# A change to a kernel

A Trainium2 kernel in raw Bass. Each change is traced through the code before it is run; then its result is given, and at the end why.

## The inputs

From the reference program:

~~~python
D_MODEL = 1024
BATCH = 1
SEQ = 256
DEPTH = 1
DEC_BATCH = 8
DEC_SEQ = 1
PAST_LEN = 2048
PAGE_SIZE = 128
HG_HEADS = 8
HG_KEY = 128
HG_VAL = D_MODEL // HG_HEADS
HG_KW = HG_HEADS * HG_KEY
HG_VW = HG_HEADS * HG_VAL
HG_CHUNK = 32
POOL_WINDOWS = (2, 4, 8, 16)
POOL_GROUPS = 4
POOL_W = D_MODEL
POOL_GW = POOL_W // POOL_GROUPS
POOL_BUF = 15
N_EXPERTS = 32
TOP_K = 4
D_FF = D_MODEL
SWIGLU_LIMIT = 7.0
SWIGLU_ALPHA = 1.702
MOE_BLOCK = 128
PLE_DIM = 256
EPS = 1e-6
IN_COLS = 2 * HG_KW + 2 * HG_VW + POOL_W + 2 * D_MODEL
kernel_name = "hgrn2_pool_gated_moe_ple_step"
_drawn_inputs = setup_inputs
def setup_inputs(seed: int = 0) -> dict:
    key = jax.random.key(seed)
    ks = iter(jax.random.split(key, 32))
    def nrm(shape, scale):
        return scale * jax.random.normal(next(ks), shape, jnp.float32)
    def gain(shape):
        return 1.0 + nrm(shape, 0.05)
    return {
        "x_prompt": nrm((BATCH, SEQ, D_MODEL), 1.0),
        "x_sample": nrm((DEC_BATCH, DEC_SEQ, D_MODEL), 1.0),
        "p_prompt": nrm((DEPTH, BATCH, SEQ, PLE_DIM), 1.0),
        "p_sample": nrm((DEPTH, DEC_BATCH, DEC_SEQ, PLE_DIM), 1.0),
        "state_hgrn": nrm((DEPTH, DEC_BATCH, HG_HEADS, HG_KEY, HG_VAL), 0.5),
        "state_pool": nrm((DEPTH, DEC_BATCH, POOL_BUF, POOL_W), 1.0),
        "g_mix": gain((DEPTH, D_MODEL)),
        "w_in": nrm((DEPTH, D_MODEL, IN_COLS), D_MODEL ** -0.5),
        "hg_lb_logits": nrm((DEPTH + 1, HG_KW), 0.1),
        "hg_norm": gain((DEPTH, HG_VAL)),
        "w_pool": nrm((DEPTH, POOL_GROUPS, POOL_GW, POOL_GW), POOL_GW ** -0.5),
        "pool_scale": gain((DEPTH, POOL_W)),
        "w_out": nrm((DEPTH, D_MODEL, D_MODEL), D_MODEL ** -0.5),
        "g_ffn": gain((DEPTH, D_MODEL)),
        "w_router": nrm((DEPTH, D_MODEL, N_EXPERTS), D_MODEL ** -0.5),
        "b_router": nrm((DEPTH, N_EXPERTS), 0.01),
        "w_gate": nrm((DEPTH, N_EXPERTS, D_MODEL, D_FF), D_MODEL ** -0.5),
        "b_gate": nrm((DEPTH, N_EXPERTS, D_FF), 0.01),
        "w_up": nrm((DEPTH, N_EXPERTS, D_MODEL, D_FF), D_MODEL ** -0.5),
        "b_up": nrm((DEPTH, N_EXPERTS, D_FF), 0.01),
        "w_down": nrm((DEPTH, N_EXPERTS, D_FF, D_MODEL), D_FF ** -0.5),
        "b_down": nrm((DEPTH, N_EXPERTS, D_MODEL), 0.01),
        "g_ple": gain((DEPTH, D_MODEL)),
        "w_ple_gate": nrm((DEPTH, D_MODEL, D_MODEL), D_MODEL ** -0.5),
        "w_ple_proj": nrm((DEPTH, PLE_DIM, D_MODEL), PLE_DIM ** -0.5),
        "g_final": gain((D_MODEL,)),
    }
def setup_inputs(seed=0):
    import zlib
    import numpy as np
    out = dict(_drawn_inputs(seed))
    spreads = {}
    factors = {'b_gate': 8.0, 'b_up': 8.0, 'b_down': 8.0, 'g_ple': 7.31}
    for name, (base, spread) in spreads.items():
        noise = np.random.default_rng([zlib.crc32(name.encode()), seed]).standard_normal(out[name].shape)
        drawn = base * np.exp(spread * noise) if base else spread * noise
        out[name] = __import__('jax').numpy.asarray(drawn.astype(out[name].dtype))
    for name, factor in factors.items():
        out[name] = (out[name] * factor).astype(out[name].dtype)
    return out
~~~

## The kernel

This version passes the check below. Parts that the changes do not touch are left out, as marked.

~~~python
from contextlib import ExitStack
import numpy as np
import concourse.bass as bass
from concourse import mybir
F32 = mybir.dt.float32
I32 = mybir.dt.int32
U32 = mybir.dt.uint32
ALU = mybir.AluOpType
ACT = mybir.ActivationFunctionType
AX_X = mybir.AxisListType.X
P = 128
D = 1024
SEQ = 256
NS = 8
T = SEQ + NS
TS = (P, P, NS)
NT = len(TS)
ORD = (2, 0, 1)
KD = D // P
# ... lines 20 to 23 left out
BUF = 15
NE = 32
TOPK = 4
CAP = 64
NBLK = -(-T // CAP)
NTAB = NBLK * NE + 2
LIMIT = 7.0
ALPHA = 1.702
EPS = 1e-6
FAR = 4096.0
HALF = 512
PLE = 256
GRAN = 2048
NGRAN = 3 * D * D // (P * GRAN)
RING = 16
PAIRS = NE // 2
PER = 2
# ... lines 41 to 45 left out
def bank_jobs():
    jobs = []
# ... lines 48 to 76 left out
        for half in range(2):
# ... lines 78 to 96 left out
    jobs.append((("lg",), 0, "v"))
    jobs.append((("rank",), 1, "v"))
    jobs.append((("count",), 2, "v"))
# ... lines 100 to 113 stand in the diff
          w_up, b_up, w_down, b_down, g_ple, w_ple_gate, w_ple_proj, g_final,
          y_prompt, y_sample, new_hgrn_prompt, new_pool_prompt, new_hgrn_sample, new_pool_sample):
    jobs = bank_jobs()
    order = {name: n for n, (name, _, _) in enumerate(jobs)}
    drainer = {name: e for name, _, e in jobs}
    drain_count, before = {}, {}
    seen, last = {"a": 0, "v": 0}, {}
    for name, bank, e in jobs:
        seen[e] += 1
        drain_count[name] = seen[e]
        before[name] = last.get(bank)
        last[bank] = name
    with ExitStack() as ctx:
        def sem(name):
            return ctx.enter_context(nc.semaphore(name))
        arena = ctx.enter_context(nc.sbuf_tensor("arena", [P, 53200], F32))
        bank = [ctx.enter_context(nc.psum_tensor(f"bank{n}", [P, HALF], F32)) for n in range(8)]
        at = [0]
        def take(floats):
            at[0] += floats
            assert at[0] <= 53200, at[0]
            return at[0] - floats
        def view(start, floats, rows=P):
            return arena[0:rows, start:start + floats]
        R = take(NGRAN * GRAN)
        X = take(3 * D)
        HT = take(KD * T)
        HG = take(5 * KD * T)
        V = take(3 * D)
        OG = take(3 * D)
        TMP = take(2 * HALF)
        G0 = take(D)
        G12 = take(2 * D)
        ident = view(take(P), P)
# ... lines 148 to 150 left out
        BAND = take(4 * (144 + P))
# ... lines 152 to 154 left out
        LB = take(8)
        lb = view(LB, 8)
        omlb = view(take(8), 8)
        lgin = view(OG, P)
# ... lines 159 to 164 stand in the diff
        fs = view(take(64), 64).rearrange("p (h b) -> p h b", h=H)
        ks = view(take(64), 64).rearrange("p (h b) -> p h b", h=H)
        ebl = view(take(64), 64).rearrange("p (h n) -> p h n", h=H)
        qk_s = view(take(64), 64).rearrange("p (h b) -> p h b", h=H)
        qk = view(take(8), 8, NS)
        def rows3(start):
            return view(start, 3 * D).rearrange("p (t d) -> p t d", t=3)
        def heads(start):
            return view(start, KD * T).rearrange("p (k t) -> p k t", k=KD)
        x = rows3(X)
        hT = heads(HT)
# ... lines 176 to 198 left out
        band0 = [view(BAND + g * 144, 144) for g in range(4)]
        band1 = [view(BAND + 4 * 144 + g * P, P) for g in range(4)]
# ... lines 201 to 207 stand in the diff
        y_sb = sig_sb = view(G12 + D, D)
        g_sb = actT = view(TMP, D)
        u_sb = act_sb = view(G0, D)
        comb = view(BAND, T)
# ... lines 212 to 228 left out
        ssum, rsum = small(1), small(1)
        wT = view(HG + 10240, T)
# ... lines 231 to 242 stand in the diff
        s_dve = sem("vector_step")
        s_act = sem("scalar_step")
# ... lines 245 to 248 left out
        ld = {n: sem(f"{n}_loaded") for n in names}
        s_rows = sem("normalised_rows_ready")
        s_sumsq = sem("squares_summed")
# ... lines 252 to 269 left out
        s_oh = sem("token_selectors_ready")
        s_ohw = sem("weighted_selectors_ready")
        s_used = sem("granule_used")
# ... lines 273 to 282 left out
        s_xe = sem("expert_input_ready")
        s_cT = sem("combine_matrix_in_psum")
        s_c = sem("combine_matrix_ready")
# ... lines 286 to 289 left out
        s_mix = sem("combined_rows_in_psum")
        s_free23, s_free45, s_free6 = (sem(f"banks_{n}_added_to_x") for n in ("23", "45", "6"))
        s_esel = sem("expert_selector_ready")
        s_h2s = sem("sample_rows_in_second_row_group")
# ... lines 294 to 301 stand in the diff
            ins.then_inc(filled, 1)
        def wait_filled(eng, name):
            eng.wait_ge(filled, order[name] + 1)
        def wait_drained(eng, name):
            eng.wait_ge(drained[drainer[name]], drain_count[name])
        def drain_done(ins, name):
            ins.then_inc(drained[drainer[name]], 1)
        def job_bank(name):
            return bank[jobs[order[name]][1]]
        def lanes(t):
            return slice(0, TS[t])
        def toks(t):
            return slice(t * P, t * P + TS[t])
        def halves(h):
            return slice(h * HALF, (h + 1) * HALF)
        def pieces(t):
            return range(2 if t < 2 else 4)
        def cols(t, n):
            return halves(n) if t < 2 else slice(n * 256, (n + 1) * 256)
        def piece(name):
            _, t, n = name
            return job_bank(name)[:, :] if t < 2 else job_bank(name)[32 * n:32 * n + NS, 0:256]
# ... lines 324 to 338 left out
        def _(sp):
# ... lines 340 to 349 left out
            ple = w_ple_gate[0].rearrange("(g j p) n -> g p j n", j=2, p=P)
            def load_experts(i, e):
                for n in range(PER):
                    for m in range(3):
                        for g in range(4):
                            for one in range(2):
                                at_ = 2 * NGRAN * n + 8 * m + 2 * g + one
                                sp.wait_ge(s_used, 2 * NGRAN * i + at_ + 1)
                                sp.dma_start(gran[at_ % RING], parts[m][e + 2 * n + one, g])\
                                  .then_inc(s_gr[at_ % RING], 16)
            def load_ple(blocks):
                used = NGRAN * NE * blocks + 1
# ... lines 362 to 372 stand in the diff
            for k in range(4):
                sp.dma_start(wout[:, 2 * k:2 * k + 2], w_out[0].rearrange("(k p) n -> p k n", p=P)[
                    :, 2 * k:2 * k + 2]).then_inc(ld["wout"], 16)
            sp.wait_ge(s_ust, 32)
            with sp.Fori(0, PAIRS // PER) as q:
# ... lines 378 to 390 stand in the diff
            def step(ins):
# ... lines 392 to 400 stand in the diff
            step(pool.memset(ones, 1.0))
            step(pool.memset(eps, EPS))
            pool.memset(stat, 0.0).then_inc(s_const, 1)
# ... lines 404 to 441 left out
            pool.tensor_tensor(qm, dm8.unsqueeze(1).to_broadcast([P, H, 8, 8]),
                               qh[:, :, SEQ:T].unsqueeze(3).to_broadcast([P, H, 8, 8]),
                               ALU.mult).then_inc(s_qm, 1)
# ... lines 445 to 451 stand in the diff
            pool.wait_ge(ld["hgn"], 16)
            wait_drained(pool, ("ga", 1, 1))
            for t in range(NT):
                o = og[lanes(t), t, :].rearrange("p (h v) -> p h v", h=H)
                pool.tensor_tensor(o, o, hgn[lanes(t)].unsqueeze(1).to_broadcast([TS[t], H, P]),
                                   ALU.mult).then_inc(s_ogp, 1)
            wait_drained(pool, ("o", 1, 1))
            wait_drained(pool, ("dS", 1, 1, 3))
            pool.dma_start(pscale_b, pool_scale.partition_broadcast(P)[:, 0, :]).then_inc(ld["pscale"], 16)
            pool.dma_start(bufrows, rows_of).then_inc(ld["bufrows"], 16)
            pool.dma_start(gffn_b, g_ffn.partition_broadcast(P)[:, 0, :]).then_inc(ld["gffn"], 16)
# ... lines 463 to 467 left out
            pool.dma_start(new_pool_sample[0, :, BUF - 1, :], u[0:NS, 2, :]).then_inc(s_ust, 16)
            pool.wait_ge(ld["pscale"], 16)
            wait_drained(pool, ("gb", 1, 1))
            for t in ORD:
                pool.tensor_tensor(gb[lanes(t), t, :], gb[lanes(t), t, :], pscale_b[lanes(t)],
                                   ALU.mult).then_inc(s_gbs, 1)
            wait_filled(pool, ("dT", KD - 1))
# ... lines 475 to 477 left out
            for r in range(4):
# ... lines 479 to 490 stand in the diff
                if before[name]:
                    wait_drained(pe, before[name])
            def turn_rows(tag, src, ready, n_used=0, tiles=range(NT)):
# ... lines 494 to 510 left out
            def wait_turned(tag, tiles=range(NT)):
                for t in tiles:
                    for half in range(2 if t < 2 else 1):
                        wait_drained(pe, (tag, t, half))
# ... lines 515 to 535 left out
            def sample_rows(kind, chunks):
# ... lines 537 to 542 left out
                for k in range(KD):
                    for j in range(4):
                        c, at_ = chunks[j // per], width * (j % per)
                        ins = pe.matmul(job_bank(name)[32 * j:32 * j + NS, 0:width], hT[:, k, toks(2)],
                                        w_slot[c % NSLOT][:, k, at_:at_ + width], start=(k == 0), stop=(k == KD - 1))
                        if k == KD - 1:
# ... lines 549 to 555 stand in the diff
                for h in range(H):
# ... lines 557 to 786 left out
            GATE, UP, AT, XG, Y, CT = bank[0:2], bank[2:4], bank[4:6], bank[6:8], bank[0:2], bank[7]
            def hp(one):
                return slice(CAP * one, CAP * one + CAP)
            def every_other(k):
                first = 2 * P * (k // 2) + k % 2
                return slice(first, first + 2 * P - 1, 2)
            def gather(ks, signal=None):
                for k in ks:
                    for t in range(2):
                        ins = pe.matmul(XG[k // 4][:, (k % 4) * P:(k % 4 + 1) * P], h2[:, t, every_other(k)], oh[:, t, :],
                                        start=(k % 4 == 0 and t == 0), stop=False, skip_group_check=True)
                        if signal and k % 4 == 0 and t == 0:
                            ins.then_inc(signal, 1)
            def gather_samples():
# ... lines 801 to 807 left out
            def turn_half(out, src, c):
                for j in range(4):
# ... lines 810 to 816 stand in the diff
                        turn, place = divmod(2 * NGRAN * n + 8 * m + 2 * g + one, RING)
                        pe.wait_ge(s_gr[place], i0 * (16 * 2 * NGRAN // RING) + 16 * (turn + 1))
                        yield gran[place]
                def products(m, out, src, first):
                    for g in range(4):
                        if m == 2 and g % 2 == 0:
                            pe.wait_ge(s_aTs, 2 * i + g // 2 + 1)
                        if m == 0 and g == 2:
                            pe.wait_ge(s_xe, 2 * i + 2)
                        w = list(granules(m, g))
                        for j in range(2):
                            k = 2 * g + j
                            for c in range(2):
                                for one in range(2):
                                    ins = pe.matmul(out[c][hp(one), :],
                                                    src[:, k * P + CAP * one:k * P + CAP * one + CAP],
                                                    w[one][:, j, halves(c)], start=(first and k == 0),
                                                    stop=(k == KD - 1))
                                    if m == 1 and k == 0 and c == 0 and one == 0:
# ... lines 836 to 841 stand in the diff
                pe.wait_ge(s_free23, i + 1)
                for r in range(4):
                    rows = slice(r * NE, (r + 1) * NE)
                    pe.matmul((GATE + UP)[r][:, :], esel[rows], bias_gu[rows], start=True, stop=False,
# ... lines 846 to 876 stand in the diff
            pe.wait_ge(s_h2s, 1)
            gather(range(4))
# ... lines 879 to 881 left out
            gather(range(6, KD))
            gather_samples()
# ... lines 884 to 910 stand in the diff
                wait_filled(act, name)
                drain_done(act.activation(dst, src, ACT.Copy), name)
            def turned(tag, dst, tiles=range(NT)):
                for t in tiles:
                    for half in range(2 if t < 2 else 1):
                        name = (tag, t, half)
                        if drainer[name] == "a":
                            turned_bank(name, dst, copy_out)
            chain = [0]
            def rms(s, n, done, lane=0):
                act.wait_ge(s_act, chain[0])
                act.activation(s, s, ACT.Sqrt, bias=eps[lane:lane + s.shape[0]], scale=1.0 / n).then_inc(done, 1)
            def sum_squares(src, dst, s):
                chain[0] += 1
                act.activation(dst, src, ACT.Square, accum_out=s).then_inc(s_act, 1)
            def squares(scratch, count, tiles=range(NT)):
                for t in tiles:
                    for tag in after_x[count]:
                        wait_drained(act, (tag, t, pieces(t)[-1]))
                    s = stat[lanes(t), 4 * count + t:4 * count + t + 1]
                    sum_squares(x[lanes(t), t, :], scratch[lanes(t)], s)
# ... lines 932 to 937 stand in the diff
            act.wait_ge(s_x, 48)
# ... lines 939 to 943 left out
            for h in range(H):
                wait_filled(act, ("f", h))
                drain_done(act.activation(fh[:, h, :], job_bank(("f", h))[:, 0:T], ACT.Sigmoid), ("f", h))
# ... lines 947 to 1019 left out
            for j in range(4):
                name = ("u", "s", j)
                wait_filled(act, name)
                dst = (u if j < 2 else gb)[0:NS, 2, halves(j % 2)]
# ... lines 1024 to 1032 left out
            act.activation(h2[32:32 + NS, 2, :], h2[0:NS, 2, :], ACT.Copy).then_inc(s_h2s, 1)
# ... lines 1034 to 1038 left out
            def rows_in(i, c):
                act.wait_ge(s_xg, 2 * i + c + 1)
                act.activation(xT_e[:, halves(c)], bank[6 + c][:, :], ACT.Copy).then_inc(s_xe, 1)
            copy_out(("wT",), wT, bank[3][:, 0:T])
# ... lines 1043 to 1081 stand in the diff
            def step(ins):
                chain[0] += 1
                ins.then_inc(s_dve, 1)
                dve.wait_ge(s_dve, chain[0])
            def copy_out(name, dst, src):
                wait_filled(dve, name)
                drain_done(dve.tensor_copy(dst, src), name)
            def turned(tag, dst, tiles=range(NT)):
                for t in tiles:
                    for half in range(2 if t < 2 else 1):
                        name = (tag, t, half)
                        if drainer[name] == "v":
                            turned_bank(name, dst, copy_out)
            def normalise(count, gain, dst, tiles=range(NT)):
                for t in tiles:
                    dve.wait_ge(s_sumsq, 3 * count + (ORD.index(t) if count == 1 else t) + 1)
                    s = stat[lanes(t), 4 * count + t:4 * count + t + 1]
                    step(dve.reciprocal(s, s))
                    dve.scalar_tensor_tensor(dst[lanes(t), t, :], x[lanes(t), t, :], s, gain[lanes(t)],
                                             ALU.mult, ALU.mult).then_inc(s_rows, 1)
            dve.wait_ge(s_const, 1)
            for g, w in enumerate(WINDOWS):
                dve.tensor_scalar(dw8[:, g, :], ident[0:NS, 0:NS], 1.0 / w - 1.0, None, ALU.mult)
            dve.wait_ge(ld["gmix"], 16)
# ... lines 1106 to 1111 stand in the diff
            dve.tensor_tensor(l0, l0, m, ALU.subtract)
            dve.tensor_tensor(l1, l1, m, ALU.subtract).then_inc(s_lb, 1)
# ... lines 1114 to 1276 left out
            def select_tokens(i):
                mine = slot_tab[:, :, bass.ds(2 * i, 2)].unsqueeze(3).to_broadcast([P, NT, 2, CAP])
                dve.tensor_tensor(by_expert(oh), slots, mine, ALU.is_equal).then_inc(s_oh, 1)
# ... lines 1280 to 1283 left out
            def select_experts(i):
                mine = eis[:, bass.ds(2 * i, 2)].unsqueeze(2).to_broadcast([P, 2, CAP])
                dve.tensor_copy(esel.rearrange("p (e c) -> p e c", e=2), mine).then_inc(s_esel, 1)
# ... lines 1287 to 1342 left out
            drain_done(dve.tensor_reduce(stat[0:8, 16:17], bank[2][0:8, 0:NE], AX_X, ALU.max), ("count",))
            wait_drained(dve, ("count",))
            dve.tensor_scalar(flag, stat[0:1, 16:17], CAP + 0.5, None, ALU.is_gt).then_inc(s_tab, 1)
            for t in range(2):
                add_to_x("bd", t)
            for half in range(2):
                name, xs = ("bd2", half), x[0:NS, 2, halves(half)]
                wait_filled(dve, name)
                drain_done(dve.tensor_tensor(xs, job_bank(name)[0:NS, :], xs, ALU.add), name)
            wait_drained(dve, name)
# ... lines 1353 to 1363 stand in the diff
                ins.then_inc(s_gclip, 1)
                dve.wait_ge(s_gsig, i + 1)
                dve.tensor_tensor(g_sb, g_sb, sig_sb, ALU.mult).then_inc(s_dloop, 1)
                dve.wait_ge(s_up, i + 1)
# ... lines 1368 to 1374 stand in the diff
                for c in range(2):
                    dve.wait_ge(s_aT, 2 * i + c + 1)
# ... lines 1377 to 1418 stand in the diff
_OUTS = [(1, SEQ, D), (NS, 1, D), (1, 1, H, P, P), (1, 1, BUF, D), (1, NS, H, P, P), (1, NS, BUF, D)]
def kernel(**inputs):
# ... lines 1421 to 1424 left out
    for name in _INS:
        a = np.ascontiguousarray(inputs[name])
        arrays[f"in_{name}_dram"] = a
        args.append(nc.dram_tensor(f"in_{name}_dram", a.shape, mybir.dt.from_np(a.dtype), kind="ExternalInput").ap())
    for i, shape in enumerate(_OUTS):
        args.append(nc.dram_tensor(f"out_{i}_dram", shape, F32, kind="ExternalOutput").ap())
# ... lines 1431 to 1433 left out
~~~

## The check

Each version is built for the chip and then run in the instruction-level simulator with its race detector on. The run must end, and the outputs must be finite and agree with the reference within bounds. A version can fail by a data race, a semaphore race, a deadlock, NaN or inf, wrong values, a read of memory that it has not written, or a refusal by the build. The simulator fills memory that was never written with NaN and refuses most reads of bytes that still belong to an earlier tile.

## Change 1, to the kernel above

~~~diff
--- before.py
+++ after.py
@@ -100,14 +100,14 @@
     jobs.append((("wT",), 3, "a"))
     jobs += [(("bd", t, half), (4, 5, 3, 0)[2 * t + half], "v") for t in range(2) for half in range(2)]
     jobs += [(("bd2", half), 1 + half, "v") for half in range(2)]
-    jobs += [(("pp", t, half), (0, 1, 2, 3)[2 * t + half], "a") for t in range(2) for half in range(2)]
-    jobs += [(("pp", 2, j), 4, "a") for j in range(4)]
-    for (t, half), n, e in zip(((0, 0), (0, 1), (1, 0), (1, 1), (2, 0)), (5, 6, 0, 1, 2), "avava"):
-        jobs.append((("h3T", t, half), n, e))
-    for t in range(2):
-        for half in range(2):
-            jobs.append((("pg", t, half), (3, 4, 5, 6)[2 * t + half], "a"))
-    jobs += [(("pg", 2, j), 0, "a") for j in range(4)]
+    for r in ("", "2"):
+        jobs += [(("pp" + r, t, half), 6 + half, "a") for t in range(2) for half in range(2)]
+        jobs += [(("pp" + r, 2, j), 6, "a") for j in range(4)]
+        jobs += [(("xT" + r, 0, 0), 7, "a"), (("xT" + r, 0, 1), 0, "v"), (("pg" + r, 0, 0), 2, "a")]
+        jobs += [(("xT" + r, 1, 0), 5, "a"), (("xT" + r, 1, 1), 6, "v"), (("xT" + r, 2, 0), 1, "v")]
+        jobs.append((("pg" + r, 0, 1), 3, "a"))
+        jobs += [(("pg" + r, 2, j), 4, "a") for j in range(4)]
+        jobs += [(("pg" + r, 1, 0), 7, "a"), (("pg" + r, 1, 1), 0, "a")]
     return jobs
 def build(nc, x_prompt, x_sample, p_prompt, p_sample, state_hgrn, state_pool, g_mix, w_in,
           hg_lb_logits, hg_norm, w_pool, pool_scale, w_out, g_ffn, w_router, b_router, w_gate, b_gate,
@@ -159,6 +159,8 @@
         lbt = view(take(32), 32)
         hgn = view(take(P), P)
         br_b = view(take(NE), NE)
+        gple = view(take(KD), KD)
+        power = view(take(1), 1)
         stat = view(take(32), 32)
         eps = view(take(1), 1)
         flag = view(take(1), 1, 1).bitcast(I32)
@@ -201,7 +203,7 @@
         h2 = rows3(OG)
         gran = [view(HG + (g - 8) * GRAN if 8 <= g < 12 else R + (g if g < 8 else g - 4) * GRAN, GRAN).rearrange(
             "p (j n) -> p j n", j=2) for g in range(RING)]
-        wproj = gran[4]
+        wproj = view(HG + 8192, 2048).rearrange("p (k n) -> p k n", k=2)
         bias_gu = view(V, HALF)
         bias_dd = view(V + HALF, HALF)
         xT_e = view(G12, D)
@@ -231,12 +233,13 @@
         assert small.at <= 2048
         ptok = view(BAND + T, 3 * PLE).rearrange("p (t d) -> p t d", t=3)
         pT = view(V + 2 * D, 2 * T).rearrange("p (k t) -> p k t", k=2)
-        pps = [view(HG + 8192, D), view(HG + 8192 + D, D), view(V + D, D)]
-        gple_b, gfin_b = gran[5][:, 0, :], gran[5][:, 1, :]
-        h3 = rows3(R + 12288)
-        pgs = rows3(R + 15360)
-        yout = rows3(R + 18432)
-        sq = view(R + 21504, D)
+        pps = rows3(R + 12288)
+        gfin_b = view(R + 10240, D)
+        xo = rows3(R + 16384)
+        xT = heads(R + 19456)
+        pgs = rows3(HG)
+        yout = rows3(HG + 3072)
+        sq = view(TMP, D)
         filled = sem("bank_filled")
         drained = {"a": sem("bank_drained_by_scalar"), "v": sem("bank_drained_by_vector")}
         s_pool = sem("pool_step")
@@ -294,8 +297,16 @@
         s_end = sem("experts_done")
         s_stst = sem("prompt_state_stored")
         s_dloop = sem("vector_step_in_expert")
+        s_x3 = sem("x_of_tile_has_all_experts")
+        s_sq3 = sem("squares_before_gate_summed")
+        s_r3 = sem("rms_before_gate_ready")
         s_xfin = sem("x_final")
+        s_sqf = sem("final_squares_summed")
+        s_fin = sem("final_rms_ready")
+        s_xog = sem("final_rows_times_gain")
         s_yout = sem("y_ready")
+        s_yout_a = sem("first_half_of_last_tile_ready")
+        s_kept = sem("old_pool_rows_stored")
         s_out = sem("outputs_stored")
         n_out = [0]
         def fill_done(ins, name):
@@ -362,11 +373,19 @@
                 for g in range(4):
                     sp.wait_ge(s_used, used + g)
                     sp.dma_start(gran[g], ple[g]).then_inc(ld["ple"], 16)
-                sp.wait_ge(s_used, used + 4)
-                sp.dma_start(wproj, w_ple_proj[0].rearrange("(k p) n -> p k n", p=P)).then_inc(ld["wproj"], 16)
                 sp.wait_ge(s_used, used + 5)
-                sp.dma_start(gple_b, g_ple.partition_broadcast(P)[:, 0, :]).then_inc(ld["gple"], 16)
                 sp.dma_start(gfin_b, g_final.partition_broadcast(P)).then_inc(ld["gfin"], 16)
+            def store_y(r):
+                for n, (dst, src) in enumerate(((y_prompt[0, toks(0), :], yout[:, 0, :]),
+                                                (y_sample[:, 0, :], yout[0:NS, 2, :]),
+                                                (y_prompt[0, toks(1), halves(0)], yout[:, 1, halves(0)]),
+                                                (y_prompt[0, toks(1), halves(1)], yout[:, 1, halves(1)]))):
+                    if n == 2:
+                        sp.wait_ge(s_yout_a, r + 1)
+                    else:
+                        sp.wait_ge(s_yout, 3 * r + (1, 2, 0, 3)[n])
+                    sp.dma_start(dst, src).then_inc(s_out, 16)
+                sp.wait_ge(s_out, 16 * (4 * r + 4))
             sp.dma_start(wpool, w_pool[0].rearrange("g (k p) n -> p g k n", p=P)).then_inc(ld["wpool"], 16)
             wait_filled(sp, ("o", 1, 1))
             sp.wait_ge(s_stst, 16)
@@ -378,13 +397,13 @@
                 load_experts(PER * q, 2 * PER * q)
             load_ple(1)
             more = sp.value_load(flag)
+            store_y(0)
             with sp.If(more > 0):
-                for n in ("ple", "wproj", "gple", "gfin"):
-                    sp.wait_ge(ld[n], 64 if n == "ple" else 16)
                 with sp.Fori(1, NBLK) as b:
                     with sp.Fori(0, PAIRS // PER) as q:
                         load_experts(b * PAIRS + PER * q, 2 * PER * q)
                 load_ple(NBLK)
+                store_y(1)
         @block.gpsimd
         def _(pool):
             chain = [0]
@@ -392,9 +411,6 @@
                 chain[0] += 1
                 ins.then_inc(s_pool, 1)
                 pool.wait_ge(s_pool, chain[0])
-            def store(dst, src):
-                pool.dma_start(dst, src).then_inc(s_out, 16)
-                n_out[0] += 1
             step(pool.memset(ident, 0.0))
             step(pool.affine_select(out=ident, in_=ident, compare_op=ALU.not_equal, fill=1.0, base=0,
                                     pattern=[[-1, P]], channel_multiplier=1))
@@ -445,7 +461,7 @@
             pool.wait_ge(s_prepa, 5)
             pool.memset(score, 0.0).then_inc(s_sczero, 1)
             for b in range(NS):
-                store(new_pool_sample[0, b, 0:BUF - 1, :], state_pool[0, b, 1:BUF, :])
+                pool.dma_start(new_pool_sample[0, b, 0:BUF - 1, :], state_pool[0, b, 1:BUF, :]).then_inc(s_kept, 16)
             for b in range(NS):
                 wait_drained(pool, ("vb", b, 3))
                 pool.dma_start(new_hgrn_sample[0, b].rearrange("h k v -> k h v"), s0[:, b]).then_inc(s_snst, 16)
@@ -479,12 +495,32 @@
                 rows = slice(r * NE, (r + 1) * NE)
                 pool.dma_start(bias_gu[rows], (b_gate, b_up)[r // 2][0][:, halves(r % 2)]).then_inc(ld["bias"], 16)
                 pool.dma_start(bias_dd[rows], b_down[0][:, halves(r % 2)]).then_inc(ld["bdown"], 16)
-            for t in range(2):
-                pool.wait_ge(s_yout, t + 1)
-                store(y_prompt[0, toks(t), :], yout[:, t, :])
-            pool.wait_ge(s_yout, 3)
-            store(y_sample[:, 0, :], yout[0:NS, 2, :])
-            pool.wait_ge(s_out, 16 * n_out[0])
+            wait_filled(pool, ("x1", 1, 1))
+            pool.dma_start(wproj, w_ple_proj[0].rearrange("(k p) n -> p k n", p=P)).then_inc(ld["wproj"], 16)
+            pool.wait_ge(s_kept, 16 * NS)
+            step(pool.memset(power, -0.5))
+            def finish(r1):
+                for t in range(NT):
+                    pool.wait_ge(s_sq3, 3 * r1 + t + 1)
+                    s = stat[lanes(t), 8 + t:9 + t]
+                    step(pool.tensor_scalar(s, s, EPS, None, ALU.add))
+                    pool.tensor_tensor(s, s, power[lanes(t)], ALU.pow).then_inc(s_r3, 1)
+                for t, c, n in ((0, 13, 2), (2, 14, 3), (1, 17, 5)):
+                    s = stat[lanes(t), c:c + 1]
+                    if t < 2:
+                        pool.wait_ge(s_sqf, 5 * r1 + n - 1)
+                        first = stat[:, c - 1:c]
+                        step(pool.tensor_scalar(first, first, EPS, None, ALU.add))
+                        pool.wait_ge(s_sqf, 5 * r1 + n)
+                        step(pool.tensor_tensor(s, s, first, ALU.add))
+                    else:
+                        pool.wait_ge(s_sqf, 5 * r1 + n)
+                        step(pool.tensor_scalar(s, s, EPS, None, ALU.add))
+                    pool.tensor_tensor(s, s, power[lanes(t)], ALU.pow).then_inc(s_fin, 1)
+            finish(0)
+            more = pool.value_load(flag)
+            with pool.If(more > 0):
+                finish(1)
         @block.tensor
         def _(pe):
             def begin(name):
@@ -549,7 +585,8 @@
                             fill_done(ins, (kind, "s", j))
             pe.wait_ge(s_const, 1)
             pe.wait_ge(ld["lbin"], 16)
-            fill_done(pe.transpose(bank[7][:, 0:16], lgin[0:16, :], ident[0:16, 0:16]), ("lb",))
+            pe.wait_ge(ld["gple"], 16)
+            fill_done(pe.transpose(bank[7][:, 0:24], lgin[0:24, :], ident[0:24, 0:24]), ("lb",))
             turn_rows("hT", htok, lambda t: (s_rows, t + 1))
             wait_turned("hT")
             for kind in ("f", "q"):
@@ -810,7 +847,20 @@
                     k = 4 * c + j
                     ins = pe.transpose(out[c][:, j * P:(j + 1) * P], src[:, every_other(k)], ident)
                 return ins
-            def pair(i0, n):
+            def project(r, t, n):
+                name = ("pp" + r, t, n)
+                begin(name)
+                for k in range(2):
+                    for j in ((n,) if t < 2 else range(4)):
+                        ins = pe.matmul(piece(("pp" + r, t, j)), pT[:, k, toks(t)], wproj[:, k, cols(t, j)],
+                                        start=(k == 0), stop=(k == 1))
+                        if k == 0 and (t, n, r) == (0, 0, ""):
+                            ins.then_inc(s_used, 1)
+                        if k == 0 and (t, n, r) == (1, 0, ""):
+                            ins.then_inc(s_used, 1)
+                        if k == 1:
+                            fill_done(ins, ("pp" + r, t, j))
+            def pair(i0, n, last=False):
                 i = i0 + n
                 def granules(m, g):
                     for one in range(2):
@@ -836,6 +886,11 @@
                                         ins.then_inc(s_used, 1)
                                     if j == 1 and c == 1 and not (g == 3 and one == 1):
                                         ins.then_inc(s_used, 1)
+                        if last and m == 2 and g == 0:
+                            pe.wait_ge(s_c, i + 1)
+                            project("", 1, 1)
+                        if last and m == 2 and g == 1:
+                            project("", 2, 0)
                     return ins
                 pe.wait_ge(s_esel, i + 1)
                 pe.wait_ge(s_xe, 2 * i + 1)
@@ -846,31 +901,78 @@
                               tile_position=(r * NE, 0))
                 for m, (out, done) in enumerate(((GATE, s_gate), (UP, s_up))):
                     products(m, out, xT_e, False).then_inc(done, 1)
-                pe.wait_ge(s_oh, i + 2)
                 pe.wait_ge(s_free6, i + 1)
-                gather(range(4), s_used)
+                if last:
+                    pe.wait_ge(ld["wproj"], 16)
+                    for n_ in range(2):
+                        project("", 0, n_)
+                else:
+                    pe.wait_ge(s_oh, i + 2)
+                    gather(range(4), s_used)
                 pe.wait_ge(s_actr, i + 1)
                 pe.wait_ge(s_free45, i + 1)
                 for c in range(2):
                     turn_half(AT, act_sb, c).then_inc(s_aT, 1)
                 pe.wait_ge(s_ohw, i + 1)
+                if last:
+                    project("", 1, 0)
+                    wait_drained(pe, ("pp", 0, 1))
                 for t in range(NT):
                     ins = pe.transpose(CT[:, toks(t)], ohw[lanes(t), t, :], ident[lanes(t), lanes(t)])
                 ins.then_inc(s_cT, 1)
                 products(2, Y, actT, True).then_inc(s_y, 1)
                 pe.wait_ge(s_c, i + 1)
-                gather(range(4, KD), s_used)
-                gather_samples()
+                if not last:
+                    gather(range(4, KD), s_used)
+                    gather_samples()
                 pe.wait_ge(s_ys, 2 * i + 2)
-                for t, banks in ((0, UP), (1, AT)):
+                def mix(t):
                     for c in range(2):
-                        ins = pe.matmul(banks[c][:, :], comb[:, toks(t)], y_sb[:, halves(c)], start=True, stop=True)
+                        out = (UP, AT)[t][c][:, :] if t < 2 else bank[6][32 * c:32 * c + NS, :]
+                        ins = pe.matmul(out, comb[:, toks(t)], y_sb[:, halves(c)], start=True, stop=True)
                     ins.then_inc(s_mix, 1)
-                pe.wait_ge(s_xe, 2 * i + 3)
-                for c in range(2):
-                    ins = pe.matmul(bank[6][32 * c:32 * c + NS, :], comb[:, toks(2)], y_sb[:, halves(c)],
-                                    start=True, stop=True)
-                ins.then_inc(s_mix, 1)
+                mix(0)
+                mix(1)
+                if last:
+                    wait_drained(pe, ("pp", 2, 3))
+                    finish("", mix)
+                else:
+                    pe.wait_ge(s_xe, 2 * i + 3)
+                    mix(2)
+            def finish(r, mix=None):
+                first = 3 if r else 0
+                def turn(t):
+                    pe.wait_ge(s_x3, first + t + 1)
+                    n = TS[t]
+                    for half in range(2 if t < 2 else 1):
+                        name = ("xT" + r, t, half)
+                        begin(name)
+                        for j, k in enumerate(range(4 * half, 4 * half + 4) if t < 2 else range(KD)):
+                            ins = pe.transpose(job_bank(name)[:, j * n:(j + 1) * n], x[0:n, t, k * P:(k + 1) * P],
+                                               ident[0:n, 0:n])
+                        fill_done(ins, name)
+                def gate(t, half):
+                    name = ("pg" + r, t, half)
+                    begin(name)
+                    for k in range(KD):
+                        if k % 4 == 0 and (t < 2 or k == 0):
+                            wait_drained(pe, ("xT" + r, t, k // 4))
+                        for n in ((half,) if t < 2 else range(4)):
+                            ins = pe.matmul(piece(("pg" + r, t, n)), xT[:, k, toks(t)], gran[k // 2][:, k % 2, cols(t, n)],
+                                            start=(k == 0), stop=(k == KD - 1))
+                            if k == KD - 1:
+                                fill_done(ins, ("pg" + r, t, n))
+                turn(0)
+                if mix:
+                    mix(2)
+                pe.wait_ge(ld["ple"], 128 if r else 64)
+                gate(0, 0)
+                turn(1)
+                turn(2)
+                gate(0, 1)
+                gate(2, 0)
+                gate(1, 0)
+                gate(1, 1)
             for t in (0, 2):
                 wait_turned("h2T", (t,))
             pe.wait_ge(s_oh, 1)
@@ -884,27 +986,27 @@
             for name in [("count",), ("bd", 0, 1), ("bd", 1, 1), ("bd2", 0), ("bd2", 1)]:
                 wait_drained(pe, name)
             pe.wait_ge(ld["bias"], 64)
-            with pe.Fori(0, PAIRS // PER) as q:
+            with pe.Fori(0, PAIRS // PER - 1) as q:
                 for n in range(PER):
                     pair(PER * q, n)
+            for n in range(PER):
+                pair(PAIRS - PER, n, last=(n == PER - 1))
             more = pe.value_load(flag)
             with pe.If(more > 0):
+                pe.wait_ge(s_out, 64)
+                pe.wait_ge(s_oh, PAIRS + 1)
+                gather(range(KD))
+                gather_samples()
                 with pe.Fori(1, NBLK) as b:
                     with pe.Fori(0, PAIRS // PER) as q:
                         for n in range(PER):
                             pair(b * PAIRS + PER * q, n)
-                pe.wait_ge(ld["ple"], 128)
-                pe.wait_ge(ld["wproj"], 32)
-            pe.wait_ge(ld["wproj"], 16)
-            product("pp", 0, pT, wproj, 2)
-            pe.wait_ge(s_end, 1)
-            product("pp", 1, pT, wproj, 2)
-            product("pp", 2, pT, wproj, 2)
-            turn_rows("h3T", h3, lambda t: (s_rows, t + 7))
-            pe.wait_ge(ld["ple"], 64)
-            for t in range(NT):
-                wait_turned("h3T", (t,))
-                product("pg", t, hT, None)
+                pe.wait_ge(s_xe, 2 * NBLK * PAIRS + 2)
+                for t in range(2):
+                    for n in range(2):
+                        project("2", t, n)
+                project("2", 2, 0)
+                finish("2")
         @block.scalar
         def _(act):
             def copy_out(name, dst, src):
@@ -932,6 +1034,7 @@
                     rms(s, D, s_sumsq)
             act.dma_start(gmix_b, g_mix.partition_broadcast(P)[:, 0, :]).then_inc(ld["gmix"], 16)
             act.dma_start(lgin[0:16, :], hg_lb_logits.rearrange("d (h k) -> (d h) k", k=P)).then_inc(ld["lbin"], 16)
+            act.dma_start(lgin[16:24, :], g_ple.rearrange("o (k p) -> (o k) p", p=P)).then_inc(ld["gple"], 16)
             act.dma_start(hgn, hg_norm.partition_broadcast(P)[:, 0, :]).then_inc(ld["hgn"], 16)
             act.dma_start(br_b, b_router.partition_broadcast(P)[:, 0, :]).then_inc(ld["br"], 16)
             act.dma_start(wr, w_router[0].rearrange("(k p) e -> p k e", p=P)).then_inc(ld["wr"], 16)
@@ -1043,39 +1146,87 @@
             act.wait_ge(s_tab, 1)
             rows_in(0, 0)
             rows_in(0, 1)
-            def pair(i):
+            def projected(r, t, n):
+                name = ("pp" + r, t, n)
+                copy_out(name, pps[lanes(t), t, cols(t, n)], piece(name))
+            def pair(i, last=False):
                 act.wait_ge(s_gclip, i + 1)
                 act.activation(sig_sb, g_sb, ACT.Sigmoid, scale=ALPHA).then_inc(s_gsig, 1)
+                if last:
+                    projected("", 0, 0)
+                    projected("", 0, 1)
+                    projected("", 1, 0)
                 act.wait_ge(s_cT, i + 1)
                 act.activation(comb, bank[7][:, 0:T], ACT.Copy).then_inc(s_c, 1)
+                if last:
+                    projected("", 1, 1)
+                    for j in range(4):
+                        projected("", 2, j)
                 act.wait_ge(s_y, i + 1)
                 act.activation(y_sb[:, halves(0)], bank[0][:, :], ACT.Copy).then_inc(s_ys, 1)
-                rows_in(i + 1, 0)
-                rows_in(i + 1, 1)
-            with act.Fori(0, PAIRS) as i:
+                if not last:
+                    rows_in(i + 1, 0)
+                    rows_in(i + 1, 1)
+            def finish(r):
+                first = 3 if r else 0
+                def turned_x(t):
+                    name = ("xT" + r, t, 0)
+                    wait_filled(act, name)
+                    for j in range(4):
+                        ins = act.activation(xT[:, j, toks(t)], job_bank(name)[:, j * P:(j + 1) * P], ACT.Copy,
+                                             scale=gple[:, j:j + 1])
+                    drain_done(ins, name)
+                def sum_x(t):
+                    act.wait_ge(s_x3, first + t + 1)
+                    act.activation(sq[lanes(t)], x[lanes(t), t, :], ACT.Square, scale=1.0 / 32,
+                                   accum_out=stat[lanes(t), 8 + t:9 + t]).then_inc(s_sq3, 1)
+                def gated(t, n):
+                    name, c = ("pg" + r, t, n), (32 * n if t == 2 else 0)
+                    wait_filled(act, name)
+                    act.wait_ge(s_r3, (4 if r else 0) + (1, 2, 4)[t])
+                    drain_done(act.activation(pgs[lanes(t), t, cols(t, n)], piece(name), ACT.Sigmoid,
+                                              scale=stat[c:c + TS[t], 8 + t:9 + t]), name)
+                def sum_final(t, n, c):
+                    w = halves(n) if t < 2 else slice(0, D)
+                    act.wait_ge(s_xfin, 5 * (1 if r else 0) + (0, 3, 2)[t] + n + 1)
+                    act.activation(sq[lanes(t), w], xo[lanes(t), t, w], ACT.Square, scale=1.0 / 32,
+                                   accum_out=stat[lanes(t), c:c + 1]).then_inc(s_sqf, 1)
+                turned_x(0)
+                sum_x(0)
+                turned_x(1)
+                sum_x(1)
+                sum_x(2)
+                gated(0, 0)
+                gated(0, 1)
+                for n in range(4):
+                    gated(2, n)
+                for n in range(2):
+                    sum_final(0, n, 12 + n)
+                sum_final(2, 0, 14)
+                gated(1, 0)
+                sum_final(1, 0, 16)
+                gated(1, 1)
+                sum_final(1, 1, 17)
+                act.wait_ge(s_fin, 3 * (1 if r else 0) + 3)
+                act.wait_ge(s_xog, (1 if r else 0) + 1)
+                act.activation(yout[:, 1, halves(0)], pgs[:, 1, halves(0)], ACT.Copy,
+                               scale=stat[:, 17:18]).then_inc(s_yout_a, 1)
+            with act.Fori(0, PAIRS - 1) as i:
                 pair(i)
+            pair(PAIRS - 1, last=True)
+            finish("")
             more = act.value_load(flag)
             with act.If(more > 0):
+                act.wait_ge(s_out, 64)
+                rows_in(PAIRS, 0)
+                rows_in(PAIRS, 1)
                 with act.Fori(1, NBLK) as b:
                     with act.Fori(0, PAIRS) as e:
                         pair(b * PAIRS + e)
-            act.activation(stat[:, 31:32], eps, ACT.Sqrt)
-            act.wait_ge(s_end, 1)
-            squares(sq, 2)
-            for t in range(NT):
-                for n in pieces(t):
-                    copy_out(("pp", t, n), pps[t][lanes(t), cols(t, n)], piece(("pp", t, n)))
-            turned("h3T", hT)
-            for t in range(NT):
-                for n in pieces(t):
-                    name = ("pg", t, n)
-                    wait_filled(act, name)
-                    drain_done(act.activation(pgs[lanes(t), t, cols(t, n)], piece(name), ACT.Sigmoid), name)
-            for t in range(NT):
-                act.wait_ge(s_xfin, t + 1)
-                s = stat[lanes(t), 12 + t:13 + t]
-                sum_squares(x[lanes(t), t, :], sq[lanes(t)], s)
-                rms(s, D, s_sumsq)
+                for t in range(NT):
+                    for n in pieces(t):
+                        projected("2", t, n)
+                finish("2")
         @block.vector
         def _(dve):
             chain = [0]
@@ -1106,6 +1257,7 @@
             normalise(0, gmix_b, htok)
             l0, l1, m = lbt[:, 0:8], lbt[:, 8:16], lbt[:, 16:24]
             wait_filled(dve, ("lb",))
+            dve.tensor_copy(gple, bank[7][:, 16:24])
             drain_done(dve.tensor_copy(lbt[:, 0:16], bank[7][:, 0:16]), ("lb",))
             wait_drained(dve, ("lb",))
             step(dve.tensor_tensor(m, l0, l1, ALU.max))
@@ -1353,11 +1505,12 @@
             dve.memset(stat[:, 20:21], 0.0).then_inc(s_free23, 1)
             dve.memset(stat[:, 21:22], 0.0).then_inc(s_free6, 1)
             dve.memset(stat[:, 23:24], 0.0).then_inc(s_free45, 1)
-            def pair(i):
+            def pair(i, last=False):
                 dve.wait_ge(s_xg, 2 * i + 2)
                 weigh_tokens(i)
                 dve.wait_ge(s_ohw, i + 1)
-                select_tokens(i + 1)
+                if not last:
+                    select_tokens(i + 1)
                 dve.wait_ge(s_gate, i + 1)
                 for c in range(2):
                     ins = dve.tensor_scalar(g_sb[:, halves(c)], bank[c][:, :], LIMIT, None, ALU.min)
@@ -1368,7 +1521,8 @@
                 for c in range(2):
                     ins = dve.tensor_scalar(u_sb[:, halves(c)], bank[2 + c][:, :], LIMIT, -LIMIT, ALU.min, ALU.max)
                 ins.then_inc(s_uclip, 1)
-                select_experts(i + 1)
+                if not last:
+                    select_experts(i + 1)
                 dve.wait_ge(s_dloop, i + 1)
                 dve.wait_ge(s_uclip, i + 1)
                 dve.scalar_tensor_tensor(act_sb, u_sb, 1.0, g_sb, ALU.add, ALU.mult).then_inc(s_actr, 1)
@@ -1377,42 +1531,78 @@
                     dve.tensor_copy(actT[:, halves(c)], bank[4 + c][:, :]).then_inc(s_aTs, 1)
                 dve.wait_ge(s_y, i + 1)
                 dve.tensor_copy(y_sb[:, halves(1)], bank[1][:, :]).then_inc(s_ys, 1)
-                for t, done in ((0, s_free23), (1, s_free45), (2, s_free6)):
+                def add_tile(t, done):
                     dve.wait_ge(s_mix, 3 * i + t + 1)
                     for c in range(2):
                         xs = x[lanes(t), t, halves(c)]
                         src = bank[2 + 2 * t + c][:, :] if t < 2 else bank[6][32 * c:32 * c + NS, :]
                         ins = dve.tensor_tensor(xs, src, xs, ALU.add)
                     ins.then_inc(done, 1)
-                dve.wait_ge(s_free6, i + 2)
-            with dve.Fori(0, PAIRS) as i:
+                if last:
+                    finish("", add_tile)
+                else:
+                    for t, done in ((0, s_free23), (1, s_free45), (2, s_free6)):
+                        add_tile(t, done)
+                    dve.wait_ge(s_free6, i + 2)
+            def finish(r, add_tile=None):
+                r1 = 1 if r else 0
+                free = (s_free23, s_free45, s_free6)
+                def all_in(t):
+                    if add_tile:
+                        add_tile(t, free[t])
+                        dve.wait_ge(free[t], PAIRS + 1)
+                    dve.memset(stat[:, 21 + t:22 + t], 0.0).then_inc(s_x3, 1)
+                def turned_x(t):
+                    name = ("xT" + r, t, 1 if t < 2 else 0)
+                    wait_filled(dve, name)
+                    for j, k in enumerate(range(4, KD) if t < 2 else range(KD)):
+                        ins = dve.tensor_scalar(xT[:, k, toks(t)], job_bank(name)[:, j * TS[t]:(j + 1) * TS[t]],
+                                                gple[:, k:k + 1], None, ALU.mult)
+                    drain_done(ins, name)
+                def final(t, w, n):
+                    wait_drained(dve, ("pg" + r, t, n))
+                    o = pgs[lanes(t), t, w]
+                    step(dve.tensor_tensor(o, pps[lanes(t), t, w], o, ALU.mult))
+                    dve.tensor_tensor(xo[lanes(t), t, w], x[lanes(t), t, w], o, ALU.add).then_inc(s_xfin, 1)
+                def scale(t, w, c):
+                    dve.wait_ge(s_fin, 3 * r1 + (1, 3, 2)[t])
+                    b = stat[lanes(t), c:c + 1]
+                    dve.scalar_tensor_tensor(yout[lanes(t), t, w], xo[lanes(t), t, w], b, gfin_b[lanes(t), w],
+                                             ALU.mult, ALU.mult).then_inc(s_yout, 1)
+                for t in range(2):
+                    all_in(t)
+                turned_x(0)
+                all_in(2)
+                turned_x(1)
+                turned_x(2)
+                dve.wait_ge(s_r3, 4 * r1 + 3)
+                for c in range(1, 4):
+                    ins = dve.tensor_copy(stat[32 * c:32 * c + NS, 10:11], stat[0:NS, 10:11])
+                ins.then_inc(s_r3, 1)
+                dve.wait_ge(ld["gfin"], 32 if r else 16)
+                final(0, halves(0), 0)
+                final(0, halves(1), 1)
+                final(2, slice(0, D), 3)
+                scale(0, slice(0, D), 13)
+                scale(2, slice(0, D), 14)
+                final(1, halves(0), 0)
+                dve.wait_ge(s_xfin, 5 * r1 + 4)
+                dve.tensor_tensor(pgs[:, 1, halves(0)], xo[:, 1, halves(0)], gfin_b[:, halves(0)], ALU.mult)\
+                   .then_inc(s_xog, 1)
+                final(1, halves(1), 1)
+                scale(1, halves(1), 17)
+            with dve.Fori(0, PAIRS - 1) as i:
                 pair(i)
+            pair(PAIRS - 1, last=True)
             more = dve.value_load(flag)
             with dve.If(more > 0):
+                dve.wait_ge(s_out, 64)
+                select_tokens(PAIRS)
+                select_experts(PAIRS)
                 with dve.Fori(1, NBLK) as b:
                     with dve.Fori(0, PAIRS) as e:
                         pair(b * PAIRS + e)
-                dve.wait_ge(ld["gple"], 32)
-                dve.wait_ge(ld["gfin"], 32)
-            dve.memset(stat[:, 22:23], 0.0).then_inc(s_end, 1)
-            dve.wait_ge(ld["gple"], 16)
-            normalise(2, gple_b, h3)
-            turned("h3T", hT)
-            dve.wait_ge(ld["gfin"], 16)
-            for t in range(NT):
-                for n in pieces(t):
-                    wait_drained(dve, ("pg", t, n))
-                    o = pgs[lanes(t), t, cols(t, n)]
-                    ins = dve.tensor_tensor(o, pps[t][lanes(t), cols(t, n)], o, ALU.mult)
-                step(ins)
-                xs = x[lanes(t), t, :]
-                dve.tensor_tensor(xs, xs, pgs[lanes(t), t, :], ALU.add).then_inc(s_xfin, 1)
-            for t in range(NT):
-                dve.wait_ge(s_sumsq, 9 + t + 1)
-                s = stat[lanes(t), 12 + t:13 + t]
-                step(dve.reciprocal(s, s))
-                dve.scalar_tensor_tensor(yout[lanes(t), t, :], x[lanes(t), t, :], s, gfin_b[lanes(t)],
-                                         ALU.mult, ALU.mult).then_inc(s_yout, 1)
+                finish("2")
 _INS = ["x_prompt", "x_sample", "p_prompt", "p_sample", "state_hgrn", "state_pool", "g_mix", "w_in",
         "hg_lb_logits", "hg_norm", "w_pool", "pool_scale", "w_out", "g_ffn", "w_router", "b_router", "w_gate",
         "b_gate", "w_up", "b_up", "w_down", "b_down", "g_ple", "w_ple_gate", "w_ple_proj", "g_final"]
~~~

### Trace

1. Hunks in order.
 - `bank_jobs`: tail jobs renamed `pp`, `xT`, `pg` per round `""` and `"2"`, with new banks.
 - Buffers: `gple` [P,8], `power`; `wproj` to HG+8192; `pps` R+12288, `gfin_b` R+10240, `xo` R+16384, `xT` R+19456, `pgs` HG, `yout` HG+3072, `sq` TMP.
 - Semaphores: `s_x3`, `s_sq3`, `s_r3`, `s_sqf`, `s_fin`, `s_xog`, `s_yout_a`, `s_kept`.
 - sync: `store_y`. pool: `wproj` load, `finish` with pow.
 - tensor: 24-row `lb` transpose, `project`, `pair(last)`, `finish`.
 - scalar: `projected`, `finish`. vector: `finish`, `all_in`, `final`, `scale`.

2. `s_used` budget. A normal pair gives 7+1+7, one per gather, and 7: 24. The last pair replaces the two gather increments by `project("",0,0)` and `project("",1,0)`, so 24 again. The second comes before `products(2)`, one granule early. The first round's waits run from 385 to 390, that is granules 368 to 373, all in m=1. With 16 initial credits (their increments are left out), value 385+g means granule 368+g is read. No waiter in that round sees the early one; in the other branch `store_y(0)` comes first.

3. Does the tail overwrite a live granule? The last expert pair's places are 8..15 (m=0), 0..7 (m=1), 8..15 (m=2). `pps` covers places 6 and 7, written after `pp` fills, which PE issues after UP; matmuls complete in program order, as the Trainium skill's TensorE page states. `xo`, `xT`, `pgs`, `yout` lie in places 8..15, written only after `s_x3`, hence after Y. `sq` overlays `actT`; `sum_x(0)` also follows `s_x3`. These close. `wproj` now lands at HG+8192 after `x1` is filled; the tenants of those bytes then are partly in left-out lines, so nothing is concluded there.

4. Fill order. PE fills pp00, pp01, pp10, pp11, four pp2, xT00, xT01, pg00, xT10, xT11, xT20, pg01, four pg2, pg10, pg11. The job list has the same order, so each `wait_filled` number is right.

5. Drain order. `drain_count` numbers a drain by its place among that engine's jobs. Let B be the scalar drains before the tail. The list gives pp = B+1..B+8, xT00 = B+9, pg00 = B+10, xT10 = B+11, pg01 = B+12. Does the scalar queue drain so? Its `finish` runs `turned_x(0)`, `sum_x(0)`, `turned_x(1)`, `sum_x(1)`, `sum_x(2)`, then `gated(0, 0)`. The actual increments are xT00 = B+9, xT10 = B+10, pg00 = B+11. Two are swapped.

6. Who waits on the swapped numbers? PE's `gate(1, 0)` waits for xT10 at B+11: late, harmless. Vector's `final(0, halves(0), 0)` does `wait_drained(dve, ("pg", 0, 0))`, which is B+10, met by `turned_x(1)`. It then reads and rewrites `pgs[:, 0, halves(0)]`, which `gated(0, 0)` writes.

7. Could another wait order them? Before that `final`, vector waits `s_r3` ≥ 3, which pool raises after `s_sq3` = 3, from `sum_x(2)`. That precedes `gated(0, 0)` on the scalar queue, so it says nothing about it. `ld["gfin"]` is a load. The three column-10 copies are vector's own, and raise `s_r3` to 4; `gated(0, 0)` needs only 1. So a scalar write and a vector read and write of the same SBUF bytes are unordered. This is a race.

8. PSUM reuse in the tail. `("xT",1,1)` is in bank 6, whose preceding job is pp 2,3; `begin` waits only for that drain. But `mix(2)` writes bank 6 in between, outside the job list, and vector's `add_tile(2)` reads `bank[6][32 * c:32 * c + NS, :]`. Does PE wait for that read before `turn(1)`? It waits `s_x3` ≥ 2, raised by `all_in(1)`, before `all_in(2)` in vector's code. `gate(0,0)` in between waits for xT01's drain, from `turned_x(0)`, also ahead of `all_in(2)`. So the transposes into bank 6 are unordered with the read of tile 2's expert sum. The PSUM page calls same bank and quadrant access by two engines a collision, and the overwrite could also damage the sum.

9. Other tail banks. xT00 in 7 waits for pp11; xT01 in 0 and xT20 in 1 follow `s_ys`; pg00, pg01 in 2, 3 follow `s_x3` ≥ 1; xT10 in 5 and pg2 in 4 follow `s_x3` ≥ 2. pg10 in 7 waits for xT00, pg11 in 0 for xT01. These hold.

10. Deadlock check. In the last pair scalar drains pp00, pp01, pp10 before `s_cT`; PE needs pp00 and pp01 before the CT transposes. pp11 waits `s_c`, pp2 waits for pp10. `turned_x(0)` on vector needs only `turn(0)`, and `all_in(2)` needs `mix(2)`, issued after `turn(0)`. No cycle.

11. Counters. `s_xfin` gives 1,2 (tile 0), 3 (tile 2), 4,5 (tile 1), matching `(0, 3, 2)[t] + n + 1`. `s_sqf` and `s_fin` follow the order 0, 2, 1. `s_r3` reaches 4 only after vector saw 3. `s_out` waits for all 64. Square with scale 1/32 divides by 1024, and eps is added once.

12. Weighing. Two unordered pairs sit on the path every run takes: bank 6, transposes against the add of tile 2, and `pgs` half 0, sigmoid against the product. The bank 6 pair comes first in the tail. Neither depends on the overflow branch, and a race detector that follows semaphore order should report one. Wrong values could follow, but the forecast is a data race.

Verdict before the run: it fails with a data race (chance of passing: 4 in 100).

### Result

The version failed with a data race.

~~~text
PsumBankConflict: PSUM bank conflict (core 0): PE WRITE(bank6) and the earlier DVE READ(bank6) both use PSUM bank 6, partitions 0-31, and nothing orders them: the earlier instruction is DVE instruction #610 and engine PE is only synchronized with DVE instructions through #609.
Prior Instruction I-4794 : DVE TensorTensor wait:S[combined_rows_in_psum]>=48 out=[dt.float32@arena_set+26624:[[53200, 8], [1, 512]]] in=[dt.float32@bank6_set:[[512, 8], [1, 512]], dt.float32@arena_set+26624:[[53200, 8], [1, 512]]] op=AluOpType.add 
Current Instruction I-2971 :  PE Matmult wait:S[bank_drained_by_scalar]>=48 out=[dt.float32@bank6_set:[[512, 128], [1, 128]]] in=[dt.float32@arena_set+50560:[[53200, 128], [1, 128]], dt.float32@arena_set+26112:[[53200, 128], [1, 128]]] start_tensor_calc=True stop_tensor_calc=True is_transpose=True tile_size=(128, 128) tile_position=(0, 0) 
~~~

## Trying a fix

Step 8 found this: PE I-2971 is `turn(1)`'s transpose into bank 6, past `s_x3` ≥ 2 only; DVE #610 (I-4794) is `add_tile(2)`'s read after `s_mix` ≥ 48. Steps 5 and 6's drain swap and round `"2"`'s unguarded `project` into bank 6 are mended too.

~~~diff
--- before.py
+++ after.py
@@ -943,5 +943,5 @@
                 first = 3 if r else 0
                 def turn(t):
-                    pe.wait_ge(s_x3, first + t + 1)
+                    pe.wait_ge(s_x3, first + (1, 3, 3)[t])
                     n = TS[t]
                     for half in range(2 if t < 2 else 1):
@@ -1003,4 +1003,5 @@
                             pair(b * PAIRS + PER * q, n)
                 pe.wait_ge(s_xe, 2 * NBLK * PAIRS + 2)
+                pe.wait_ge(s_free6, NBLK * PAIRS + 1)
                 for t in range(2):
                     for n in range(2):
@@ -1194,8 +1195,8 @@
                 turned_x(0)
                 sum_x(0)
+                gated(0, 0)
                 turned_x(1)
                 sum_x(1)
                 sum_x(2)
-                gated(0, 0)
                 gated(0, 1)
                 for n in range(4):
~~~

`s_x3` ≥ 3 follows tile 2's add, whose `mix(2)` PE issues before `turn(1)`, so no cycle arises. Scalar now drains xT00, pg00, xT10, pg01 as listed; `gated(0, 0)` needs only `gate(0, 0)` and `s_r3` ≥ 1, both reachable. `s_free6` reaches 1 + NBLK * PAIRS in the overflow branch. What remains is a fault in the tail that the first run stopped short of, such as in the pow steps. A pass is likely. Chance of passing: 84 in 100.

The patched version failed with a data race.

~~~text
RaceCondition: Single-core race (core 0)
WRITE(arena) without proper synchronization with prior op WRITE(arena) which is Activation instruction #282, but this WRITE is only synchronized with Activation instructions through #276.
Prior Instruction I-3985 : ACT Activation wait:S[x_of_tile_has_all_experts]>=2 out=[dt.float32@arena_set+46464:[[53200, 128], [1, 1024]], dt.float32@arena_set+52738:[[53200, 128], [1, 1]]] in=[dt.float32@arena_set+25600:[[53200, 128], [1, 1024]], 0, 0.03125, 0] func=ActivationFunctionType.Square  update:S[squares_before_gate_summed]++1
Current Instruction I-3987 : ACT Activation wait:S[x_of_tile_has_all_experts]>=3 out=[dt.float32@arena_set+46464:[[53200, 8], [1, 1024]], dt.float32@arena_set+52739:[[53200, 8], [1, 1]]] in=[dt.float32@arena_set+26624:[[53200, 8], [1, 1024]], 0, 0.03125, 0] func=ActivationFunctionType.Square  update:S[squares_before_gate_summed]++1
~~~

### A second try, on top of the first

The first fault is gone: bank 6 no longer shows, and the run stops at one that it hid. Both instructions are scalar Squares with scale 0.03125. The prior I-3985 (#282, `s_x3` ≥ 2) is `sum_x(1)`, the current I-3987 (`s_x3` ≥ 3) `sum_x(2)`. Both write `sq` at arena+46464; their sums go to different columns, 52738 and 52739. `s_x3` comes from vector and says nothing of the earlier Square's completion, and queue order does not settle it for the check. The change dropped `sum_squares` with `rms`, whose `s_act` wait did. `sum_final(2, 0, 14)` repeats the slip: it overlaps both `sum_final(0, n)`, and `s_xfin` ≥ 3 follows neither. Each sum must wait for the earlier sums' own count, `s_sq3` or `s_sqf`.

~~~diff
--- before.py
+++ after.py
@@ -1180,4 +1180,6 @@
                 def sum_x(t):
                     act.wait_ge(s_x3, first + t + 1)
+                    if t:
+                        act.wait_ge(s_sq3, first + t)
                     act.activation(sq[lanes(t)], x[lanes(t), t, :], ACT.Square, scale=1.0 / 32,
                                    accum_out=stat[lanes(t), 8 + t:9 + t]).then_inc(s_sq3, 1)
@@ -1191,4 +1193,6 @@
                     w = halves(n) if t < 2 else slice(0, D)
                     act.wait_ge(s_xfin, 5 * (1 if r else 0) + (0, 3, 2)[t] + n + 1)
+                    if t or n:
+                        act.wait_ge(s_sqf, 5 * (1 if r else 0) + (0, 3, 2)[t] + n)
                     act.activation(sq[lanes(t), w], xo[lanes(t), t, w], ACT.Square, scale=1.0 / 32,
                                    accum_out=stat[lanes(t), c:c + 1]).then_inc(s_sqf, 1)
~~~

`sum_x(2)` now waits for `s_sq3` ≥ 2 and `sum_final(2, 0, 14)` for `s_sqf` ≥ 2, so every rewrite of `sq` follows the completed earlier one. Each new wait counts only sums already issued on the scalar queue, so no deadlock arises. `sum_final(0, 0, 12)` is ordered through `s_r3` and `s_xfin`. Vector's and pool's in-place steps have waits already. The remaining risk is an unseen fault in the last rows or the pow values. Chance of passing: 85 in 100.

The patched version passed the check.

The run confirms that the check finds no race left on the path it took; the patched version was not run on a chip. The patch cures both reported races by real waits.

Two statements need correcting. "past `s_x3` ≥ 2 only" leaves out the drain of `("xT", 0, 1)`. "Each sum must wait" is too wide: `sum_final(1, …)` was ordered through `s_fin`, and `sum_final(0, 1, 13)`, already ordered after the `sum_x` calls through `s_xfin`, writes the other half of `sq` from `sum_final(0, 0, 12)`. Their new waits are not needed.

The first try's wait in `turn(1)` also holds back the transposes into bank 5, which needed only `s_x3` ≥ 2. No output shows that a run took the overflow branch, so the round `"2"` hunk stays unproven.

## Why change 1 failed

For bank 6 the rule comes from the message and from the Trainium skill's PSUM page: two engines on one bank and quadrant must be ordered. `begin` knows only the job list, and `mix(2)` stands outside it. The old kernel waited for `s_end`, raised after `dve.wait_ge(s_free6, i + 2)`, before its tail transposes.

The second rule is the check's: two scalar-engine writes of the same SBUF bytes need a completion wait, direct or through other engines, or an explicit drain between them, and queue order alone is not accepted. It does not reach TensorE's accumulation: the matmuls of `products` write the same PSUM bytes in queue order, and that passes. The old `rms` waited on `s_act` after each sum. In the first patched version `gated(0, 0)`, waiting for `s_r3`, happened to order `sum_x(1)` after `sum_x(0)`; nothing ordered `sum_x(2)` after `sum_x(1)`.

On a chip, overlapping bank 6 accesses would do harm: the PSUM page gives `PSUM_COLLISION` with wrong reads, and an early transpose would overwrite tile 2's expert sum. The tail only writes `sq` and reads none of it, and the sums go to separate columns, so the second race would not show in the outputs. Neither was run there.

The trace in hindsight. The forecast was right, and step 8 decided it. The message's wait for 48 scalar drains is B+8 of step 5, so B is 40 and pg00's listed drain is 50.

Step 12's two unordered pairs are too few: the Squares of the tail also rewrite `sq` with no completion wait. Step 3 compared `sq` with `actT` but not with its own earlier writes.

The swap of steps 5 to 7 stands in the failing code, but no run reported it; the patched version drains in the listed order. Steps 8 and 9 examined the first round's banks, and the unguarded `project` of round `"2"` lay outside them. Step 3 left open who held `wproj`'s new bytes before; the patched version keeps that address and passed.

To carry over. When a PSUM bank is written outside the list that generates its waits, and the final barrier is replaced by per-tile counts, find for each later write into that bank the wait that covers the unlisted reader. Compare the listed drain order with each engine's real order too. When a helper that waited is dropped, look for scratch that one engine now rewrites without a completion wait.
